# A change to a kernel

A Trainium2 kernel in Tile. Each change is traced through the code before it is run; then its result is given, and at the end why.

## The reference

~~~python
import jax, jax.numpy as jnp
from jax import lax
import numpy as np
D_MODEL = 1024
BATCH = 1
SEQ = 2048
DEPTH = 1
CHUNK = 64
HEAD_DIM = 64
N_HEADS_A = 8
N_HEADS_B = 8
D_A = N_HEADS_A * HEAD_DIM
D_B = N_HEADS_B * HEAD_DIM
D_MIX = D_A + D_B
N_LEFT_CHUNKS = 8
BAND_CHUNKS = N_LEFT_CHUNKS + 1
REL_CLIP = 128
Q_BLOCK = 128
D_FF = 2816
CONV_WIDTH = 3
LN_EPS = 1e-5
DEEPNORM_ALPHA = (2.0 * DEPTH) ** 0.25
DEEPNORM_BETA = (8.0 * DEPTH) ** -0.25
PROJ_COLS = 3 * D_A + N_HEADS_A + 3 * D_B
SPLITS = (D_A, 2 * D_A, 3 * D_A, 3 * D_A + N_HEADS_A,
          3 * D_A + N_HEADS_A + D_B, 3 * D_A + N_HEADS_A + 2 * D_B)
kernel_name = "hymba_style_fox_chunkband_convffn_deepnorm"
def layer_norm(x, g, b):
    xf = x.astype(jnp.float32)
    mu = jnp.mean(xf, axis=-1, keepdims=True)
    var = jnp.mean(jnp.square(xf - mu), axis=-1, keepdims=True)
    y = (xf - mu) * lax.rsqrt(var + LN_EPS)
    return (y * g.astype(jnp.float32) + b.astype(jnp.float32)).astype(x.dtype)
def split_heads(t, n_heads):
    b, s, _ = t.shape
    return t.reshape(b, s, n_heads, HEAD_DIM).transpose(0, 2, 1, 3)
def forgetting_attention(q, k, v, log_f):
    b, h, s, d = q.shape
    n_blk = s // Q_BLOCK
    cum = jnp.cumsum(log_f.astype(jnp.float32), axis=-1)
    q_blocks = q.reshape(b, h, n_blk, Q_BLOCK, d).transpose(2, 0, 1, 3, 4)
    c_blocks = cum.reshape(b, h, n_blk, Q_BLOCK).transpose(2, 0, 1, 3)
    starts = jnp.arange(n_blk, dtype=jnp.int32) * Q_BLOCK
    k_pos = jnp.arange(s, dtype=jnp.int32)
    scale = d ** -0.5
    def one_block(args):
        qb, cb, start = args
        logits = jnp.einsum('bhqd,bhkd->bhqk', qb, k).astype(jnp.float32) * scale
        logits = logits + cb[..., :, None] - cum[..., None, :]
        q_pos = start + jnp.arange(Q_BLOCK, dtype=jnp.int32)
        causal = k_pos[None, :] <= q_pos[:, None]
        logits = jnp.where(causal, logits, -jnp.inf)
        p = jax.nn.softmax(logits, axis=-1)
        return jnp.einsum('bhqk,bhkd->bhqd', p.astype(v.dtype), v)
    out = lax.map(one_block, (q_blocks, c_blocks, starts))
    return out.transpose(1, 2, 0, 3, 4).reshape(b, h, s, d)
def chunked_band_attention(q, k, v, rel_bias):
    b, h, s, d = q.shape
    n_c = s // CHUNK
    band = BAND_CHUNKS * CHUNK
    qc = q.reshape(b, h, n_c, CHUNK, d)
    pad = ((0, 0), (0, 0), (N_LEFT_CHUNKS, 0), (0, 0), (0, 0))
    kp = jnp.pad(k.reshape(b, h, n_c, CHUNK, d), pad)
    vp = jnp.pad(v.reshape(b, h, n_c, CHUNK, d), pad)
    band_idx = np.arange(n_c)[:, None] + np.arange(BAND_CHUNKS)[None, :]
    k_band = kp[:, :, band_idx].reshape(b, h, n_c, band, d)
    v_band = vp[:, :, band_idx].reshape(b, h, n_c, band, d)
    dist = (N_LEFT_CHUNKS * CHUNK + np.arange(CHUNK)[:, None]) - np.arange(band)[None, :]
    rel_idx = np.clip(dist, -REL_CLIP, REL_CLIP) + REL_CLIP
    bias = rel_bias.astype(jnp.float32)[:, rel_idx]
    valid = (np.arange(n_c)[:, None] + np.arange(band)[None, :] // CHUNK) >= N_LEFT_CHUNKS
    logits = jnp.einsum('bhcqd,bhckd->bhcqk', qc, k_band).astype(jnp.float32) * (d ** -0.5)
    logits = logits + bias[None, :, None, :, :]
    logits = jnp.where(valid[None, None, :, None, :], logits, -jnp.inf)
    p = jax.nn.softmax(logits, axis=-1)
    out = jnp.einsum('bhcqk,bhckd->bhcqd', p.astype(v.dtype), v_band)
    return out.reshape(b, h, s, d)
def token_mixer(x, w_in, b_forget, rel_bias, w_out):
    b, s, _ = x.shape
    proj = x @ w_in
    q_a, k_a, v_a, f_a, q_b, k_b, v_b = jnp.split(proj, SPLITS, axis=-1)
    log_f = jax.nn.log_sigmoid((f_a + b_forget).astype(jnp.float32)).transpose(0, 2, 1)
    y_a = forgetting_attention(split_heads(q_a, N_HEADS_A), split_heads(k_a, N_HEADS_A),
                               split_heads(v_a, N_HEADS_A), log_f)
    y_b = chunked_band_attention(split_heads(q_b, N_HEADS_B), split_heads(k_b, N_HEADS_B),
                                 split_heads(v_b, N_HEADS_B), rel_bias)
    y = jnp.concatenate([y_a, y_b], axis=1)
    y = y.transpose(0, 2, 1, 3).reshape(b, s, D_MIX)
    return y @ w_out
def conv_ffn(x, w_up, conv_w, conv_b, w_down):
    s = x.shape[1]
    u = x @ w_up
    u_pad = jnp.pad(u, ((0, 0), (CONV_WIDTH - 1, 0), (0, 0)))
    u = sum(u_pad[:, j:j + s, :] * conv_w[j] for j in range(CONV_WIDTH)) + conv_b
    value, gate = jnp.split(u, 2, axis=-1)
    return (value * jax.nn.gelu(gate)) @ w_down
def setup_inputs(seed: int = 0) -> dict:
    key = jax.random.key(seed)
    ks = jax.random.split(key, 16)
    f32 = jnp.float32
    x = jax.random.normal(ks[0], (BATCH, SEQ, D_MODEL), f32)
    col_scale = np.ones((PROJ_COLS,), np.float32)
    col_scale[2 * D_A:3 * D_A] = DEEPNORM_BETA
    col_scale[SPLITS[5]:] = DEEPNORM_BETA
    w_in = jax.random.normal(ks[1], (DEPTH, D_MODEL, PROJ_COLS), f32) * (D_MODEL ** -0.5) * jnp.asarray(col_scale)
    b_forget = jax.random.uniform(ks[2], (DEPTH, N_HEADS_A), f32, 2.0, 5.0)
    rel_bias = jax.random.normal(ks[3], (DEPTH, N_HEADS_B, 2 * REL_CLIP + 1), f32) * 0.5
    w_out = jax.random.normal(ks[4], (DEPTH, D_MIX, D_MODEL), f32) * (D_MIX ** -0.5) * DEEPNORM_BETA
    ln1_g = 1.0 + 0.05 * jax.random.normal(ks[5], (DEPTH, D_MODEL), f32)
    ln1_b = 0.02 * jax.random.normal(ks[6], (DEPTH, D_MODEL), f32)
    w_up = jax.random.normal(ks[7], (DEPTH, D_MODEL, 2 * D_FF), f32) * (D_MODEL ** -0.5)
    conv_w = jax.random.normal(ks[8], (DEPTH, CONV_WIDTH, 2 * D_FF), f32) * (CONV_WIDTH ** -0.5)
    conv_b = 0.02 * jax.random.normal(ks[9], (DEPTH, 2 * D_FF), f32)
    w_down = jax.random.normal(ks[10], (DEPTH, D_FF, D_MODEL), f32) * (D_FF ** -0.5) * DEEPNORM_BETA
    ln2_g = 1.0 + 0.05 * jax.random.normal(ks[11], (DEPTH, D_MODEL), f32)
    ln2_b = 0.02 * jax.random.normal(ks[12], (DEPTH, D_MODEL), f32)
    return {"x": x, "w_in": w_in, "b_forget": b_forget, "rel_bias": rel_bias, "w_out": w_out,
            "ln1_g": ln1_g, "ln1_b": ln1_b, "w_up": w_up, "conv_w": conv_w, "conv_b": conv_b,
            "w_down": w_down, "ln2_g": ln2_g, "ln2_b": ln2_b}
def reference(x, w_in, b_forget, rel_bias, w_out, ln1_g, ln1_b, w_up, conv_w, conv_b,
              w_down, ln2_g, ln2_b):
    for l in range(DEPTH):
        mix = token_mixer(x, w_in[l], b_forget[l], rel_bias[l], w_out[l])
        x = layer_norm(DEEPNORM_ALPHA * x + mix, ln1_g[l], ln1_b[l])
        ffn = conv_ffn(x, w_up[l], conv_w[l], conv_b[l], w_down[l])
        x = layer_norm(DEEPNORM_ALPHA * x + ffn, ln2_g[l], ln2_b[l])
    return x
_drawn_inputs = setup_inputs
def setup_inputs(seed=0):
    import zlib
    import numpy as np
    out = dict(_drawn_inputs(seed))
    spreads = {}
    factors = {'rel_bias': 7.119, 'conv_b': 6.395, 'ln2_b': 2.892}
    for name, (base, spread) in spreads.items():
        noise = np.random.default_rng([zlib.crc32(name.encode()), seed]).standard_normal(out[name].shape)
        drawn = base * np.exp(spread * noise) if base else spread * noise
        out[name] = __import__('jax').numpy.asarray(drawn.astype(out[name].dtype))
    for name, factor in factors.items():
        out[name] = (out[name] * factor).astype(out[name].dtype)
    return out
~~~

## The kernel

This version passes the check below. Parts that the changes do not touch are left out, as marked.

~~~python
import collections
import itertools
from contextlib import ExitStack
import concourse.bass as bass
import concourse.tile as tile
from concourse import mybir
from concourse._compat import with_exitstack
from concourse.masks import make_identity
F32 = mybir.dt.float32
F32R = mybir.dt.float32r
BF16 = mybir.dt.bfloat16
AF = mybir.ActivationFunctionType
ALU = mybir.AluOpType
AX = mybir.AxisListType
PSUM = bass.MemoryType.PSUM
DRAM = bass.MemoryType.DRAM
P = 128
S = 2048
D = 1024
KT = D // P
HD = 64
NP = 8
CH = 512
HS = S // 2
NCH = S // CH
TQ = CH // P
D_FF = 2816
NF = D_FF // P
BAND = 640
MROW = 96
ALPHA = 2.0 ** 0.25
EPS = 1e-5
SCALE = HD ** -0.5
NEG = -1e30
LOWEST = -3e38
PT = 3
RATE1, RATE2 = 1.2, 0.78
KV, NKB, NSUM = 5, 7, 4
DLY_E = 8
VAT = (1, 1)
WFREE = 8
LAG_P = 3
HP = 1
LAG_S = 4
LAG_R = 14
UNIT = 1.0
UNITB = 1.0
DACC, YB = 3, 1
SLOTS_A, SLOTS_B = 56, 44
HELD = 8
UP_ORDER = (1, 6, 7, 5, 2, 3, 4)
UP_SUMS = {6: ((1, 0),), 7: ((2, 1),), 5: ((1, 1), (3, 2)), 2: ((0, 0),), 3: ((1, 1),), 4: ((2, 2),)}
ADD, SUB = ALU.add, ALU.subtract
DOWN = {
    1: ((0, 0), (1, 1), ADD, (0, 0), (1, 1), ADD, ((1, 1, ADD), (0, 0, ADD))),
    2: ((1, 0), (1, 1), ADD, (0, 0), None, None, ((1, 0, ADD), (1, 1, SUB))),
    3: ((0, 0), None, None, (0, 1), (1, 1), SUB, ((0, 1, ADD), (1, 1, ADD))),
    4: ((1, 1), None, None, (1, 0), (0, 0), SUB, ((0, 0, ADD), (1, 0, ADD))),
    5: ((0, 0), (0, 1), ADD, (1, 1), None, None, ((0, 0, SUB), (0, 1, ADD))),
    6: ((1, 0), (0, 0), SUB, (0, 0), (0, 1), ADD, ((1, 1, ADD),)),
    7: ((0, 1), (1, 1), SUB, (1, 0), (1, 1), ADD, ((0, 0, ADD),)),
}
DOWN_ORDER = (
    ((3,), ((0, 1), (1, 1)), ((0, 1), (1, 1)), ()),
    ((6,), ((0, 0),), ((0, 0), (0, 1)), ()),
    ((1,), ((1, 0),), ((0, 0), (1, 1)), ()),
    ((2, 4), (), ((0, 0), (1, 0)), ((1, 0),)),
    ((5,), (), ((1, 1),), ((0, 0),)),
    ((7,), (), ((1, 0), (1, 1)), ((0, 1), (1, 1))),
)
AHEAD_L, AHEAD_P, RESERVE = 5, 2, 16
DLY_V, DLY_R, DLY_Z = 24, 16, 16
TURN = 2
BIAS = 3
UPFIX = 0
GELUS = 2
YT, YK = 0.6, 0.44
FPOS = 2, 4, 6, 8
XPOS = 8, 5, 3, 1
def f32(ap):
    return ap.bitcast(F32)
@with_exitstack
def hymba_layer(
    ctx: ExitStack,
    tc: tile.TileContext,
    x: bass.AP,
    xT: bass.AP,
    w_qk: bass.AP,
    w_v: bass.AP,
    w_f: bass.AP,
    b_f: bass.AP,
    band: bass.AP,
    band_t: bass.AP,
    w_out: bass.AP,
    ln1: bass.AP,
    w_up: bass.AP,
    conv: bass.AP,
    w_down: bass.AP,
    ln2: bass.AP,
    out: bass.AP,
):
    nc = tc.nc
    def tl(pool, shape, dt, tag, bufs=None):
        return pool.tile(shape, dt, tag=tag, name=tag, bufs=bufs)
    consts = ctx.enter_context(tc.tile_pool(name="consts", bufs=1))
    dram = ctx.enter_context(tc.tile_pool(name="dram", bufs=1, space=DRAM))
    ident = tl(consts, [P, P], F32, "ident")
    make_identity(nc, ident)
    ident_b = tl(consts, [P, P], BF16, "ident_b")
    nc.vector.tensor_copy(ident_b, ident)
    ident_r = tl(consts, [P, P], F32R, "ident_r")
    nc.vector.tensor_copy(ident_r, ident)
    causal_b = tl(consts, [P, P], BF16, "causal_b")
    nc.gpsimd.memset(causal_b, 0.0)
    nc.gpsimd.affine_select(
        out=causal_b, in_=causal_b, compare_op=ALU.is_ge, fill=NEG,
        base=0, pattern=[[-1, P]], channel_multiplier=1,
    )
    causal_t = tl(consts, [P, 2 * P], BF16, "causal_t")
    nc.gpsimd.memset(causal_t, 0.0)
# ... lines 121 to 131 left out
    for s in range(2):
# ... lines 133 to 136 left out
        nc.vector.tensor_copy(r, o)
        ones_s.append(r)
    sel = tl(consts, [4, P], F32R, "sel")
    sel_f = tl(consts, [4, P], F32, "sel_f")
# ... lines 141 to 155 left out
    cum_d = tl(dram, [8, 2, S], F32, "cum_d")
    sum_d = tl(dram, [NP, NCH, 2, CH], F32, "sum_d")
    rec_d = tl(dram, [NP, NCH, 2, 2, CH], F32, "rec_d")
    y_d = tl(dram, [NP, P, S], F32, "y_d")
    x1_d = tl(dram, [S, D], F32, "x1_d")
    h_d = tl(dram, [NF, P, S], F32, "h_d")
    x1t_d = tl(dram, [NCH, KT, P, CH], F32, "x1t_d")
    halo = tl(consts, [P, 2, NF, 2], F32, "halo")
    cw = tl(consts, [P, 2, NF, 4], F32, "cw")
    nc.sync.dma_start(cw, conv)
    def split(hi, lo, src, hi_eng, lo_eng):
        if hi_eng is nc.scalar:
            nc.scalar.activation(hi, src, AF.Copy)
        else:
            hi_eng.tensor_copy(hi, src)
        lo_eng.tensor_tensor(lo, src, f32(hi), op=ALU.subtract)
    def mm3(acc, wh, wl, mh, ml, first, last):
        nc.tensor.matmul(acc, wh, mh, start=first, stop=False)
        nc.tensor.matmul(acc, wh, ml, start=False, stop=False)
        nc.tensor.matmul(acc, wl, mh, start=False, stop=last)
    class Slots:
        def __init__(self):
            self.now, self.free, self.held = 0, [], {}
        def add(self, pool, n):
            self.free += [(0, (pool, f"slot{i}")) for i in range(n)]
        def get(self, dt=F32):
            self.now += 1
            pool, tag = slot = self.free.pop(0)[1]
            tile = tl(pool, [P, CH], dt, tag)
            self.held[id(tile)] = slot, tile
            return tile
        def put(self, *tiles, delay=0):
            self.free += [(self.now + delay, self.held.pop(id(t))[0]) for t in tiles]
            self.free.sort(key=lambda x: x[0])
    class Banks:
        def __init__(self):
            self.pools, self.n = [], 0
        def add(self, pool, n):
            self.pools += [pool] * n
            self.n = 0
        def get(self):
            self.n += 1
            return tl(self.pools[(self.n - 1) % len(self.pools)], [P, CH], F32, "acc")
    class Choice:
        def __init__(self):
            self.dve = self.pool = 0.0
        def spend(self, dve):
            self.dve += dve
        def fixed(self, eng):
            if eng is nc.vector:
                self.dve += 0.6
            else:
                self.pool += 1.23
            return eng
        def engine(self):
            if self.dve + 0.6 <= self.pool + 1.23 + BIAS:
                self.dve += 0.6
                return nc.vector
            self.pool += 1.23
            return nc.gpsimd
        def tick(self, t):
            self.dve, self.pool = max(0.0, self.dve - t), max(0.0, self.pool - t)
    choice = Choice()
    def load_weights(src, mem):
        raws = [mem.get() for _ in range(2)]
        for n in range(2):
            half = f32(raws[n]).rearrange("p (k m) -> p k m", m=P)
            nc.sync.dma_start(half, src[:, KT // 2 * n : KT // 2 * (n + 1)])
        return raws
    def split_weights(raws, mem):
        ws = []
        for raw in raws:
            ws.append((mem.get(F32R), mem.get(F32R)))
            split(*ws[-1], f32(raw), nc.scalar, nc.gpsimd)
            mem.put(raw)
        return ws
    def weights(src, mem):
        return split_weights(load_weights(src, mem), mem)
    def part(ws, k):
        ks = slice(k % (KT // 2) * P, (k % (KT // 2) + 1) * P)
        return [w[:, ks] for w in ws[k // (KT // 2)]]
    def run_all(work):
        for _ in work:
            pass
    class Stream:
        def __init__(self, work):
            self.work, self.length = work, 0.0
        def step(self):
            t = next(self.work, None)
            self.length += t or 0.0
            return t is not None
    def weave(a, dense, rate):
        done, start = 0.0, dense.length
        for unit in a:
            done += unit
            while dense.length - start < done * rate and dense.step():
                pass
    def projection(mem, banks, state):
        xs = {}
        def load_tokens(c):
            for k in range(KT):
                raw = mem.get()
                nc.sync.dma_start(raw, xT[:, k, c * CH : (c + 1) * CH])
                xs[k, c] = mem.get(F32R), mem.get(F32R)
                split(*xs[k, c], raw, nc.scalar, nc.vector)
                mem.put(raw)
# ... lines 262 to 304 left out
        ahead = weights(w_qk[0, 0], mem)
# ... lines 306 to 365 left out
    def attention_pools(st):
        side = "right"
        def pool(name, bufs, space=bass.MemoryType.SB):
            return st.enter_context(tc.tile_pool(name=name, bufs=bufs, space=space, side=side))
        yp, pp, sm, qp = pool("a_y", 1), pool("a_p", 3), pool("a_sm", 4), pool("a_q", 2)
        kv, cst = pool("a_kv", KV), pool("a_cst", 1)
        ps = pool("a_ps", 2, PSUM), pool("a_pt", 2, PSUM), pool("a_py", YB, PSUM)
        KB = []
        for n in range(NKB):
            t = tl(cst, [P, CH], F32R, f"kb{n}")
            nc.gpsimd.memset(f32(t[HD:P]), 0.0)
            nc.gpsimd.memset(f32(t[MROW : MROW + 1]), 1.0)
            KB.append(t)
        QB = []
        for n in range(2):
            t = tl(cst, [P, CH], F32R, f"qb{n}")
            nc.vector.memset(f32(t[HD:P]), 0.0)
            nc.vector.memset(f32(t[HD : HD + 2]), 1.0)
            QB.append(t)
        return yp, pp, sm, qp, kv, *ps, KB, QB
    def attention(pools, chunks, ready):
        yp, pp, sm, qp, kv, ps_s, ps_t, ps_y, KB, QB = pools
        loads = 0
        steps = 0
# ... lines 390 to 420 left out
        def maxima(p, s, c, head, qs):
# ... lines 422 to 425 left out
            KR = HD + 2
# ... lines 427 to 470 left out
        def logits(p, s, c, head, qs, acc, n, j):
            fox = p < 4
            qa, qb = qs
            KM = MROW + 1
# ... lines 475 to 509 left out
        def join(s, y, yt):
            hs = slice(HD * s, HD * s + HD)
            sw = tl(yp, [P, CH], F32, "sw", 1)
            nc.scalar.activation(sw[hs], y[HD - HD * s : P - HD * s], AF.Copy)
            nc.vector.tensor_tensor(yt[hs], y[hs], sw[hs], op=ALU.add)
# ... lines 515 to 533 left out
        def scale(p, c, yt):
            rr = tl(yp, [4, CH], F32R, "row", 1)
            nc.sync.dma_start(f32(rr), rec_d[p, c].rearrange("s l t -> (s l) t"))
            rb = tl(ps_s, [P, CH], F32, "sc")
            nc.tensor.matmul(rb, sel, rr, start=True, stop=True)
            nc.vector.tensor_tensor(yt, rb, yt, op=ALU.mult)
            nc.sync.dma_start(y_d[p, :, c * CH : (c + 1) * CH], yt)
        work = [(p, s, c) for p in range(NP) for s in range(2) for c in chunks]
# ... lines 542 to 544 left out
        later = []
# ... lines 546 to 560 left out
        def run_later(until):
            while later and later[0][0] <= until:
                later.pop(0)[1]()
        def defer(lag, fn):
            later.append((now + lag, fn))
            later.sort(key=lambda x: x[0])
        def weigh(y, v, ph, pl, w, first, last):
            nc.tensor.matmul(y[:, w], v, ph, start=first, stop=False)
            nc.tensor.matmul(y[:, w], v, pl, start=False, stop=last)
        def close(p, s, c, y, acc):
            if s == 0:
                yts[p, c] = tl(yp, [P, CH], F32, "yt", 3)
                sums[p, c] = acc
            join(s, y, yts[p, c])
            if s == 1:
                defer(LAG_S, lambda: finish(p, c, (sums[p, c], acc)))
                defer(LAG_R, lambda: scale(p, c, yts[p, c]))
        hd, qs, ahead = start(0)
        run_all(ahead)
        for i, (p, s, c) in enumerate(work):
# ... lines 581 to 592 left out
            for n, j in enumerate(order):
                run_later(now)
                tile_of = logits(p, s, c, hd, qs, acc, n, j)
                last = n == len(order) - 1
                defer(LAG_P, lambda y=y, t=tile_of, n=n, last=last: weigh(y, *t, n == 0, last))
                if last:
                    defer(LAG_P, lambda p=p, s=s, c=c, y=y, acc=acc: close(p, s, c, y, acc))
                while done * len(order) < pieces * (n + 1):
                    next(ahead, None)
                    done += 1
                now += 1
                yield UNIT if p < 4 else UNITB
            run_all(ahead)
            hd, qs = nhd, nqs
        while later:
            now += 1
            run_later(now)
    class Step:
        def __init__(self, load, prepare, multiply, slots, time):
            self.load, self.prepare, self.multiply = load, prepare, multiply
            self.slots, self.time = slots, time
    def out_steps(c, mem, zp, banks, state, done):
        cs = slice(c * CH, (c + 1) * CH)
        ys, before = [], []
        def turn(m, z0):
            z, stt = state["z"], state["stt"]
            zt = f32(z0)
            tps = banks.get()
            for t in range(TQ):
                nc.tensor.transpose(tps[:, t * P : t * P + P], zt[:, t * P : t * P + P], ident)
            mem.put(z0)
            j, d = m // 4, m % 4 * P
            for t in range(TQ):
                nc.scalar.activation(f32(z[t][j])[:, d : d + P], tps[:, t * P : t * P + P], AF.Copy)
                if m % 4 == 3:
                    nc.vector.bn_stats(stt[:, t, j], f32(z[t][j]))
        def product_step(m):
            ws = []
            def load():
                if m == 0:
                    for k in range(KT):
                        ys.append(mem.get())
                        nc.sync.dma_start(ys[k], y_d[k, :, cs])
                ws.extend(load_weights(w_out[m], mem))
            def prepare():
                ws[:] = split_weights(ws, mem)
                if m == 0:
                    for k, raw in enumerate(ys):
                        ys[k] = mem.get(F32R), mem.get(F32R)
                        split(*ys[k], raw, nc.scalar, nc.vector)
                        mem.put(raw)
            def multiply():
                if m == 0:
                    state["z"] = [[mem.get() for _ in range(2)] for _ in range(TQ)]
                    state["stt"] = tl(zp, [P, TQ, 2, 6], F32, "bn", 2)
                acc = banks.get()
                for k in range(KT):
                    mm3(acc, *part(ws, k), *ys[k], k == 0, k == KT - 1)
                    yield 0.65
                    if before and k == TURN:
                        turn(*before.pop())
                        yield 0.4
                mem.put(*sum(ws, ()))
                z0 = mem.get()
                zt = f32(z0)
                nc.sync.dma_start(zt, xT[:, m, cs])
                nc.vector.scalar_tensor_tensor(zt, zt, ALPHA, acc, op0=ALU.mult, op1=ALU.add)
                before.append((m, z0))
                if m == KT - 1:
                    mem.put(*sum(ys, ()))
                    turn(*before.pop())
                    yield 0.4
                    done()
            return Step(load, prepare, multiply, 3 if m else 19, 5.4)
        return [product_step(m) for m in range(KT)]
    def scale_add(z, scale, bias, eng):
        if eng is nc.vector:
            nc.vector.scalar_tensor_tensor(z, z, scale, bias, op0=ALU.mult, op1=ALU.add)
        else:
            nc.scalar.activation(z, z, AF.Copy, scale=scale)
            eng.tensor_tensor(z, z, bias, op=ALU.add)
    def out_norm(c, mem, zp, banks, sink, gains, state):
        z = state["z"]
        mv = tl(zp, [P, TQ, 2], F32, "mv", 2)
        sd = tl(zp, [P, TQ], F32, "sd", 2)
        for t in range(TQ):
            nc.vector.bn_aggr(mv[:, t], state["stt"][:, t])
        nc.scalar.activation(sd, mv[:, :, 1], AF.Sqrt, bias=eps_t)
        nc.vector.reciprocal(sd, sd)
        for t in range(TQ):
            for j in range(2):
                zj = f32(z[t][j])
                nc.vector.scalar_tensor_tensor(zj, zj, mv[:, t, 0:1], f32(gains[j]), op0=ALU.subtract, op1=ALU.mult)
                scale_add(zj, sd[:, t : t + 1], f32(gains[2 + j]), nc.gpsimd if j else nc.vector)
                r0 = c * CH + t * P
                nc.sync.dma_start(x1_d[r0 : r0 + P, CH * j : CH * j + CH], zj)
            yield YT
        for k in range(KT):
            tps = banks.get()
            for t in range(TQ):
                zk = f32(z[t][k // 4])[:, k % 4 * P : k % 4 * P + P]
                nc.tensor.transpose(tps[:, t * P : t * P + P], zk, ident)
            z0 = mem.get()
            zt = f32(z0)
            nc.scalar.activation(zt, tps, AF.Copy)
            sink(k, zt)
            mem.put(z0)
            if k % 4 == 3:
                mem.put(*(z[t][k // 4] for t in range(TQ)))
            yield YK
    def convolve(v, src, s, f, before):
        w0, w1, w2, cb = (cw[:, s, f, n : n + 1] for n in range(4))
        nc.scalar.activation(v, src, AF.Identity, bias=cb, scale=w2)
        nc.vector.scalar_tensor_tensor(v[:, 1:], src[:, : CH - 1], w1, v[:, 1:], op0=ALU.mult, op1=ALU.add)
        nc.vector.scalar_tensor_tensor(v[:, 2:], src[:, : CH - 2], w0, v[:, 2:], op0=ALU.mult, op1=ALU.add)
        if before is not None:
            nc.vector.scalar_tensor_tensor(v[:, 0:2], before, w0, v[:, 0:2], op0=ALU.mult, op1=ALU.add)
            nc.vector.scalar_tensor_tensor(v[:, 0:1], before[:, 1:2], w1, v[:, 0:1], op0=ALU.mult, op1=ALU.add)
    def gate(f, c, value, g, mem):
        nc.scalar.activation(f32(g), f32(g), AF.Gelu_apprx_tanh)
        nc.vector.tensor_mul(f32(value), f32(value), f32(g))
        nc.sync.dma_start(h_d[f, :, c * CH : (c + 1) * CH], f32(value))
        mem.put(value, g, delay=DLY_V)
    class Pipeline:
        def __init__(self, mem, steps, chores):
            self.mem, self.steps, self.chores = mem, steps, chores
            self.loaded = self.prepared = 0
        def ahead(self, i):
            steps = self.steps
            while self.loaded < min(len(steps), i + AHEAD_L + 1):
                need = steps[self.loaded].slots
                if self.loaded > i + AHEAD_P and len(self.mem.free) < need + RESERVE:
                    break
                steps[self.loaded].load()
                self.loaded += 1
            while self.prepared < min(self.loaded, i + AHEAD_P + 1):
                steps[self.prepared].prepare()
                self.prepared += 1
        def run(self):
            for i, step in enumerate(self.steps):
                self.ahead(i)
                choice.tick(step.time)
                run_all(step.multiply() or ())
                if self.chores:
                    self.chores.popleft()()
            while self.chores:
                self.chores.popleft()()
    def nothing():
        pass
    def ffn_up2(ca, fs, mem, banks):
        HK = KT // 2
        xs = {}
        before, steps = [], []
        def subtract(o, x, y):
            choice.engine().tensor_tensor(f32(o), f32(x), f32(y), op=ALU.subtract)
        def tokens_step(k):
            b = {}
            def load():
                for n in UP_ORDER:
                    xs[n, k] = mem.get(F32R), mem.get(F32R)
                for i in range(2):
                    for q in range(2):
                        b[i, q] = mem.get()
                        nc.sync.dma_start(f32(b[i, q]), x1t_d[ca + q, HK * i + k])
            def prepare():
                t1, t2, t3, t4 = ts = [mem.get() for _ in range(4)]
                subtract(t1, b[0, 1], b[0, 0])
                subtract(t2, b[1, 1], t1)
                subtract(t3, b[1, 1], b[0, 1])
                subtract(t4, b[1, 0], t2)
                for n, src in zip((1, 6, 7, 5, 2, 3, 4), (b[0, 0], t2, t3, t1, b[1, 0], b[1, 1], t4)):
                    split(*xs[n, k], f32(src), nc.scalar, choice.engine())
                mem.put(*b.values(), *ts)
            return Step(load, prepare, nothing, 22, 0)
        def half(src):
            return src.rearrange("p (k m) -> p k m", m=P)
        def outputs(f, r):
            choice.spend(7.7)
            c = [[f32(r[2 * i + j]) for j in range(2)] for i in range(2)]
            for q in range(2):
                vs = []
                for s in range(2):
                    last = c[s][0][:, CH - 2 :] if q else halo[:, s, f] if ca else None
                    vs.append(mem.get())
                    convolve(f32(vs[s]), c[s][q], s, f, last)
                gate(f, ca + q, *vs, mem)
            if ca + 2 < NCH:
                for s in range(2):
                    nc.vector.tensor_copy(halo[:, s, f], c[s][1][:, CH - 2 :])
            mem.put(*r.values(), delay=DLY_R)
        def block_steps(f):
            a, s, r = {}, {}, {}
            def weight_sum(o, x, y, op):
                if o not in s:
                    s[o] = mem.get()
                choice.engine().tensor_tensor(f32(s[o]), f32(x), f32(y), op=op)
                return s[o]
            operand = {
                1: lambda: a[0, 0],
                6: lambda: weight_sum(2, weight_sum(1, a[1, 0], a[1, 1], ALU.add), a[0, 0], ALU.subtract),
                7: lambda: weight_sum(3, a[0, 0], a[1, 0], ALU.subtract),
                5: lambda: s[1],
                2: lambda: a[0, 1],
                3: lambda: weight_sum(2, a[0, 1], s[2], ALU.subtract),
                4: lambda: a[1, 1],
            }
            def last_used(n):
                used = {7: (a, (0, 0), a, (1, 0), s, 3), 5: (s, 1), 3: (a, (0, 1), s, 2), 4: (a, (1, 1))}.get(n, ())
                return [d[i] for d, i in zip(used[::2], used[1::2])]
            def product_step(n):
                ops = []
                def load():
                    if n == UP_ORDER[0]:
                        for i in range(2):
                            for j in range(2):
                                a[i, j] = mem.get()
                                nc.sync.dma_start(half(f32(a[i, j])), w_up[f, :, i, HK * j : HK * j + HK])
                def prepare():
                    src = operand[n]()
                    ops.extend((mem.get(F32R), mem.get(F32R)))
                    split(*ops, f32(src), nc.scalar, choice.fixed(nc.gpsimd) if UPFIX else choice.engine())
                    mem.put(*last_used(n))
                def multiply():
                    acc = banks.get()
                    for k in range(HK):
                        ks = slice(P * k, P * k + P)
                        mm3(acc, *(o[:, ks] for o in ops), *xs[n, k], k == 0, k == HK - 1)
                    mem.put(*ops)
                    if f == fs[-1]:
                        mem.put(*(o for k in range(HK) for o in xs[n, k]))
                    if n == 1:
                        r[0] = mem.get()
                        nc.scalar.activation(f32(r[0]), acc, AF.Copy)
                    for o, u in UP_SUMS.get(n, ()):
                        choice.spend(0.65)
                        if o not in r:
                            r[o] = mem.get()
                        nc.vector.tensor_tensor(f32(r[o]), acc, f32(r[u]), op=ALU.add)
                    if n == UP_ORDER[-1]:
                        outputs(f, r)
                return Step(load, prepare, multiply, 4, 2.6)
            return [product_step(n) for n in UP_ORDER]
        return [tokens_step(k) for k in range(HK)], [x for f in fs for x in block_steps(f)]
    def ffn_down2(ca, mem, zp, banks, gains, later, end):
        HF = NF // 2
        h, w, zs, accs = {}, {}, {}, {}
        done = set()
        stt = [tl(zp, [P, TQ, 2, 6], F32, "bn2", 4) for _ in range(2)]
        def residual(i, j):
            for t in range(TQ):
                z = zs[i, j, t] = mem.get()
                r0 = (ca + i) * CH + t * P
                nc.sync.dma_start(f32(z), x1_d[r0 : r0 + P, CH * j : CH * j + CH])
        def combine(u, v, op, eng):
            src, tmp = f32(u), []
            if v is not None:
                tmp = [mem.get()]
                src = f32(tmp[0])
                choice.engine().tensor_tensor(src, f32(u), f32(v), op=op)
            hi, lo = mem.get(F32R), mem.get(F32R)
            split(hi, lo, src, nc.scalar, choice.fixed(eng))
            mem.put(*tmp)
            return hi, lo
        def add(n, t):
            for i, j, op in DOWN[n][6]:
                z = f32(zs[i, j, t])
                scale = 1.0 if (i, j, t) in done else ALPHA
                done.add((i, j, t))
                choice.spend(0.66)
                nc.vector.scalar_tensor_tensor(z, z, scale, accs[n, t], op0=ALU.mult, op1=op)
        def finish(i, ts):
            mv = tl(zp, [P, TQ, 2], F32, "mv2", 2)
            sd = tl(zp, [P, TQ], F32, "sd2", 2)
            for t in ts:
                for j in range(2):
                    choice.spend(0.6)
                    nc.vector.bn_stats(stt[i][:, t, j], f32(zs[i, j, t]))
                nc.vector.bn_aggr(mv[:, t], stt[i][:, t])
                yield
            tt = slice(ts[0], ts[-1] + 1)
            nc.scalar.activation(sd[:, tt], mv[:, tt, 1], AF.Sqrt, bias=eps_t)
            nc.vector.reciprocal(sd[:, tt], sd[:, tt])
            for t in ts:
                for j in range(2):
                    z = f32(zs[i, j, t])
                    nc.vector.scalar_tensor_tensor(z, z, mv[:, t, 0:1], f32(gains[j]),
                                                   op0=ALU.subtract, op1=ALU.mult)
                    choice.spend(0.7)
                    eng = nc.vector if len(ts) == 1 else choice.engine()
                    scale_add(z, sd[:, t : t + 1], f32(gains[2 + j]), eng)
                    r0 = (ca + i) * CH + t * P
                    nc.sync.dma_start(out[r0 : r0 + P, CH * j : CH * j + CH], z)
                    mem.put(zs[i, j, t], delay=DLY_Z)
                yield
        held = []
        def product_step(g, k, n):
            ns, blocks, rows, used = DOWN_ORDER[g]
            (i0, j0), u2, aop, (k0, l0), v2, bop, _ = DOWN[n]
            ops = []
            def load():
                for i, j in ((i0, j0), u2) if u2 else ((i0, j0),):
                    if (i, j, k) not in h:
                        h[i, j, k] = mem.get()
                        cs = slice((ca + i) * CH, (ca + i + 1) * CH)
                        nc.sync.dma_start(f32(h[i, j, k]), h_d[HF * j + k, :, cs])
                if n == ns[0]:
                    for i, j in rows:
                        w[g, k, i, j] = mem.get()
                        r0 = (HF * i + k) * P
                        nc.sync.dma_start(f32(w[g, k, i, j]), w_down[r0 : r0 + P, CH * j : CH * j + CH])
            def prepare():
                ops.extend(combine(h[i0, j0, k], u2 and h[(*u2, k)], aop, nc.vector))
                ops.extend(combine(w[g, k, k0, l0], v2 and w[(g, k, *v2)], bop, nc.gpsimd))
                if n == ns[-1]:
                    mem.put(*(w.pop((g, k, *b)) for b in rows), *(h.pop((*b, k)) for b in used))
            def multiply():
                if k == 0:
                    for t in range(TQ):
                        accs[n, t] = banks.get()
                    if n == ns[0]:
                        for i, j in blocks:
                            residual(i, j)
                        if ns == (5,):
                            later(finish(1, range(TQ)), 2 * TQ + 1)
                hold = end and ns == (7,) and k >= HF - HELD
                if hold:
                    held.append(ops)
                for t in range(TQ):
                    sl = slice(t * P, t * P + P)
                    if not hold:
                        mm3(accs[n, t], *(o[:, sl] for o in ops[:2]), *ops[2:], k == 0, k == HF - 1)
                    elif k == HF - 1:
                        for o in held:
                            mm3(accs[n, t], o[0][:, sl], o[1][:, sl], *o[2:], False, o is ops)
                    if k == HF - 1:
                        add(n, t)
                        if hold:
                            run_all(finish(0, [t]))
                if not hold:
                    mem.put(*ops)
                if k == HF - 1 and ns == (7,) and not end:
                    later(finish(0, range(TQ)), 2 * TQ + 1)
            return Step(load, prepare, multiply, 4, 2.6)
        return [product_step(g, k, n) for g, o in enumerate(DOWN_ORDER) for k in range(HF) for n in o[0]]
    with ExitStack() as st:
        small = st.enter_context(tc.tile_pool(name="small", bufs=1))
        zp = small
        mem, banks = Slots(), Banks()
        mem.add(st.enter_context(tc.tile_pool(name="d_s", bufs=1)), SLOTS_A)
        banks.add(st.enter_context(tc.tile_pool(name="d_ps", bufs=DACC, space=PSUM)), DACC)
        bf_t = tl(small, [8, 1], F32, "bf_t")
        nc.sync.dma_start(bf_t, b_f)
        gains = []
        def to_dram(c):
            return lambda k, zt: nc.sync.dma_start(x1t_d[c, k], zt)
        state = {"groups": 0}
        def dense_work():
            yield from projection(mem, banks, state)
            for n in range(4):
                gains.append(mem.get())
                src = ln1[n // 2, n % 2 * CH : n % 2 * CH + CH]
                nc.sync.dma_start(gains[n], src.partition_broadcast(P))
            for c in range(2):
                part = {}
                for step in out_steps(c, mem, zp, banks, part, nothing):
                    step.load()
                    step.prepare()
                    yield from step.multiply()
                yield from out_norm(c, mem, zp, banks, to_dram(c), gains, part)
        dense = Stream(dense_work())
        def projected(groups):
            while state["groups"] < groups:
                dense.step()
        with ExitStack() as inner:
            projected(1)
            pools = attention_pools(inner)
            weave(attention(pools, [0, 1], lambda p: projected(p // 2 + 1)), dense, RATE1)
            weave(attention(pools, [2, 3], lambda p: projected(4 + p // 2 + 1)), dense, RATE2)
        while dense.step():
            pass
        side = dict(side="right")
        mem.add(st.enter_context(tc.tile_pool(name="r_s", bufs=1, **side)), SLOTS_B)
        banks.add(st.enter_context(tc.tile_pool(name="r_ps", bufs=8 - DACC, space=PSUM, **side)), 8 - DACC)
        chores = collections.deque()
        def later(work, n):
            chores.extend([lambda: next(work, None)] * n)
        def load_norms():
            for n in range(4):
                nc.sync.dma_start(f32(gains[n]), ln2[n // 2, n % 2 * CH : n % 2 * CH + CH].partition_broadcast(P))
        def normed(c, state):
            def done():
                later(out_norm(c, mem, zp, banks, to_dram(c), gains, state), KT + TQ + 1)
                if c == NCH - 1:
                    chores.append(load_norms)
            return done
        first, up01 = ffn_up2(0, range(NF), mem, banks)
        second, up23 = ffn_up2(2, range(NF), mem, banks)
        outs = []
        for c in range(2, NCH):
            state = {}
            outs.append(out_steps(c, mem, zp, banks, state, normed(c, state)))
        for n, i in enumerate(FPOS):
            outs[0].insert(i, first[n])
        down01 = ffn_down2(0, mem, zp, banks, gains, later, False)
        for n, i in zip(range(4), XPOS):
            down01.insert(len(down01) - i, second[n])
        down23 = ffn_down2(2, mem, zp, banks, gains, later, True)
        work = Pipeline(mem, outs[0] + up01 + outs[1] + down01 + up23 + down23, chores)
        work.run()
def _pack(inputs):
    import numpy as np
    g = {k: np.asarray(v) for k, v in inputs.items()}
    x = g["x"][0]
    w_in = g["w_in"][0]
    nA = 3 * 512 + 8
    cols = {
        0: (0, 512, 1024),
        1: (nA, nA + 512, nA + 1024),
    }
    def kt(w):
        return w.reshape(KT, P, w.shape[1]).transpose(1, 0, 2)
    w_qk = np.stack([
        np.stack([kt(w_in[:, cols[p // 4][j] + P * (p % 4) :][:, :P]) for j in range(2)])
        for p in range(NP)
    ])
    w_v = np.stack([kt(w_in[:, cols[i][2] + 256 * j :][:, :256]) for i in range(2) for j in range(2)])
    w_f = kt(w_in[:, 1536:1544])
    d = (BAND - P) + np.arange(P)[:, None] - np.arange(BAND)[None, :]
    band = g["rel_bias"][0][:, np.clip(d, -128, 128) + 128]
    d = np.arange(2 * P)[None, :] - np.arange(P)[:, None]
    band_t = g["rel_bias"][0][:, np.clip(d, -128, 128) + 128]
    w_up = g["w_up"][0].reshape(KT, P, 2, NF, P).transpose(3, 1, 2, 0, 4)
    conv = np.concatenate([g["conv_w"][0], g["conv_b"]], axis=0)
    conv = conv.reshape(4, 2, NF, P).transpose(3, 1, 2, 0)
    arrays = {
        "x": x,
        "xT": kt(x.T),
        "w_qk": w_qk,
        "w_v": w_v,
        "w_f": w_f,
        "b_f": g["b_forget"][0][:, None],
        "band": band,
        "band_t": band_t,
        "w_out": g["w_out"][0].reshape(KT, P, KT, P).transpose(2, 1, 0, 3),
        "ln1": np.concatenate([g["ln1_g"], g["ln1_b"]], axis=0),
        "w_up": w_up,
        "conv": conv,
        "w_down": g["w_down"][0],
        "ln2": np.concatenate([g["ln2_g"], g["ln2_b"]], axis=0),
    }
    return {k: np.ascontiguousarray(v) for k, v in arrays.items()}
def kernel(**inputs):
    import concourse.bacc as bacc
    from concourse.bass_utils import run_bass_kernel_spmd
    nc = bacc.Bacc("TRN2", target_bir_lowering=False, num_devices=1)
    arrays, args = {}, []
    for name, a in _pack(inputs).items():
        arrays[f"in_{name}_dram"] = a
        args.append(
            nc.dram_tensor(f"in_{name}_dram", a.shape, mybir.dt.from_np(a.dtype), kind="ExternalInput").ap()
        )
    args.append(nc.dram_tensor("out_dram", (S, D), F32, kind="ExternalOutput").ap())
    with tile.TileContext(nc) as tc:
        hymba_layer(tc, *args)
    r = run_bass_kernel_spmd(nc, [arrays], core_ids=[0])
    return r.results[0]["out_dram"].reshape(1, S, D)
~~~

## The check

Each version is built for the chip and then run in the instruction-level simulator with its race detector on. The run must end, and the outputs must be finite and agree with the reference within bounds. A version can fail by a data race, a semaphore race, a deadlock, NaN or inf, wrong values, a read of memory that it has not written, or a refusal by the build. The simulator fills memory that was never written with NaN and refuses most reads of bytes that still belong to an earlier tile. Tile gives a tile its slot at its first write; tiles of one tag take their slots in the order in which the code first writes them, while other ready work may be reordered; a deadlock over slots is found when the kernel is built. The race detector takes semaphore waits and drains, with what follows from them, as order. Queue order serves between TensorE's matmuls and transposes, except in the row-tile case below; on another engine it does not order a compute instruction's write after an earlier compute instruction's read, whatever the distance. It also counts as data races, when nothing orders them, two engines on one PSUM bank and 32-partition quadrant, reads included; two matmuls from different row tiles of one tiling mode into one bank and quadrant; and two Pool instructions in which different Q7 cores both read or both write the same 16 partitions, the cores being counted from each operand's start partition. A wait on an engine's compute instruction covers its earlier compute instructions. Most reads of SBUF or PSUM bytes last written under another tensor's name are refused, padding included.

## Change 1, to the kernel above

~~~diff
--- before.py
+++ after.py
@@ -46,7 +46,7 @@
 UNIT = 1.0
 UNITB = 1.0
 DACC, YB = 3, 1
-SLOTS_A, SLOTS_B = 56, 44
+SLOTS_A, SLOTS_B = 54, 46
 HELD = 8
 UP_ORDER = (1, 6, 7, 5, 2, 3, 4)
 UP_SUMS = {6: ((1, 0),), 7: ((2, 1),), 5: ((1, 1), (3, 2)), 2: ((0, 0),), 3: ((1, 1),), 4: ((2, 2),)}
@@ -75,7 +75,8 @@
 UPFIX = 0
 GELUS = 2
 YT, YK = 0.6, 0.44
-FPOS = 2, 4, 6, 8
+FPOS = 5, 6, 7, 8
+OLEAD = 8
 XPOS = 8, 5, 3, 1
 def f32(ap):
     return ap.bitcast(F32)
@@ -733,8 +734,9 @@
                 self.ahead(i)
                 choice.tick(step.time)
                 run_all(step.multiply() or ())
-                if self.chores:
-                    self.chores.popleft()()
+                for _ in range(2 if i < 7 else 1):
+                    if self.chores:
+                        self.chores.popleft()()
             while self.chores:
                 self.chores.popleft()()
     def nothing():
@@ -946,6 +948,19 @@
         def to_dram(c):
             return lambda k, zt: nc.sync.dma_start(x1t_d[c, k], zt)
         state = {"groups": 0}
+        beats = 0
+        chores = collections.deque()
+        def later(work, n):
+            chores.extend([lambda: next(work, None)] * n)
+        def load_norms():
+            for n in range(4):
+                nc.sync.dma_start(f32(gains[n]), ln2[n // 2, n % 2 * CH : n % 2 * CH + CH].partition_broadcast(P))
+        def normed(c, state):
+            def done():
+                later(out_norm(c, mem, zp, banks, to_dram(c), gains, state), KT + TQ + 1)
+                if c == NCH - 1:
+                    chores.append(load_norms)
+            return done
         def dense_work():
             yield from projection(mem, banks, state)
             for n in range(4):
@@ -954,11 +969,17 @@
                 nc.sync.dma_start(gains[n], src.partition_broadcast(P))
             for c in range(2):
                 part = {}
-                for step in out_steps(c, mem, zp, banks, part, nothing):
+                for step in out_steps(c, mem, zp, banks, part, normed(c, part)):
                     step.load()
                     step.prepare()
-                    yield from step.multiply()
-                yield from out_norm(c, mem, zp, banks, to_dram(c), gains, part)
+                    for t in step.multiply():
+                        yield t
+                        if chores and not beat(3):
+                            chores.popleft()()
+        def beat(n):
+            nonlocal beats
+            beats += 1
+            return beats % n
         dense = Stream(dense_work())
         def projected(groups):
             while state["groups"] < groups:
@@ -973,31 +994,21 @@
         side = dict(side="right")
         mem.add(st.enter_context(tc.tile_pool(name="r_s", bufs=1, **side)), SLOTS_B)
         banks.add(st.enter_context(tc.tile_pool(name="r_ps", bufs=8 - DACC, space=PSUM, **side)), 8 - DACC)
-        chores = collections.deque()
-        def later(work, n):
-            chores.extend([lambda: next(work, None)] * n)
-        def load_norms():
-            for n in range(4):
-                nc.sync.dma_start(f32(gains[n]), ln2[n // 2, n % 2 * CH : n % 2 * CH + CH].partition_broadcast(P))
-        def normed(c, state):
-            def done():
-                later(out_norm(c, mem, zp, banks, to_dram(c), gains, state), KT + TQ + 1)
-                if c == NCH - 1:
-                    chores.append(load_norms)
-            return done
         first, up01 = ffn_up2(0, range(NF), mem, banks)
         second, up23 = ffn_up2(2, range(NF), mem, banks)
         outs = []
         for c in range(2, NCH):
             state = {}
             outs.append(out_steps(c, mem, zp, banks, state, normed(c, state)))
+        outs = outs[0] + outs[1]
+        lead = outs[:OLEAD]
         for n, i in enumerate(FPOS):
-            outs[0].insert(i, first[n])
+            lead.insert(n + i, first[n])
         down01 = ffn_down2(0, mem, zp, banks, gains, later, False)
         for n, i in zip(range(4), XPOS):
             down01.insert(len(down01) - i, second[n])
         down23 = ffn_down2(2, mem, zp, banks, gains, later, True)
-        work = Pipeline(mem, outs[0] + up01 + outs[1] + down01 + up23 + down23, chores)
+        work = Pipeline(mem, lead + up01 + outs[OLEAD:] + down01 + up23 + down23, chores)
         work.run()
 def _pack(inputs):
     import numpy as np
~~~

### Trace

1. The diff, hunk by hunk.
   - `SLOTS_A, SLOTS_B` 56/44 becomes 54/46: the tags of pools `d_s` and `r_s`.
   - `FPOS` becomes 5, 6, 7, 8, and `OLEAD = 8` is new: places of the token steps that read `x1t_d`.
   - `Pipeline.run` pops two chores after steps 0 to 6, and one afterwards.
   - `chores`, `later`, `load_norms` and `normed` move above `dense_work`; `beats` and `beat` are new.
   - `dense_work` hands `normed(c, part)` to `out_steps` for chunks 0 and 1, pops a chore on every third beat, and no longer runs `yield from out_norm(...)`. This touches z slots, tags "bn", "mv" and "sd", tag "acc", `x1_d` and `x1t_d`.
   - `outs` is flattened; `lead` takes eight steps with `lead.insert(n + i, first[n])`, and the rest follow `up01`.

2. Space. A slot is [128, 512] F32, 2 KiB per partition. 54 + 46 = 100, the same total as 56 + 44, and 4 KiB less while attention is open. No growth anywhere.

3. Do 54 slots suffice for the dense phase? `self.free.pop(0)` on an empty list would stop the build. Worst overlap in chunk 1: gains 4, ys pairs 16, weight pairs 4, chunk 1 z 8, chunk 0 z 8, one z0 of the step and one of the chore. That is 42, under 54. The peak of `projection` is in left-out lines (projection) and cannot be formed.

4. Names and closures. `beat` uses `nonlocal beats`, bound in `hymba_layer`, and is defined before the generator first runs. `normed(c, part)` receives c and the dict as arguments, so each `out_norm` keeps its own z and stt. `load_norms` is queued only for c == 3, after that chunk's norm, so ln1 gains stay for chunks 0 to 3.

5. PSUM in the dense phase. `banks` has three "acc" buffers. In one step: acc takes one buffer, a chore's tps after the third yield another, `turn` the third, and a chore after the sixth yield wants one again while acc lacks k = 6 and 7. Can this lock up? The new tps waits for a release if none of the three is free; acc's remaining matmuls write a tile that already has its slot and depend on nothing in the chore, so they are ready work and may go first. Acc's reader is the `scalar_tensor_tensor` into a z0 whose slot comes from the front of a free list with 18 or more entries, not from the chore's just-returned z0. No cycle appears.

6. Does chunk 0's norm finish inside chunk 1's steps? Each multiply yields 8 times, plus one turn for m > 0, plus one at the end of m = 7: 8 + 63 + 1 = 72 yields, 24 third beats. `later` queued KT + TQ + 1 = 13 chores. All run, so `x1t_d[0, 0..7]` is written in code before the pipeline.

7. And chunk 1's norm? At m = 7, `multiply` does `turn(...)`, `yield 0.4`, then `done()`. The chore pop in `dense_work` sits after each yield, and `done()` comes after the last one; the generator then ends, and so does the c loop. Thus 13 chores enter the deque with none run. `while dense.step(): pass` pops nothing further. The old `yield from out_norm` that wrote chunk 1 before the pipeline is gone. At `work.run()` nothing has written `x1t_d[1, *]`.

8. The new list. Lead starts as out0..out7. Inserts at 0+5 = 5, 1+6 = 7, 2+7 = 9 and 3+8 = 11 give: out0-4 at 0-4, tok0 at 5, out5 at 6, tok1 at 7, out6 at 8, tok2 at 9, out7 at 10, tok3 at 11.

9. When would the chores write what tok0 reads? Its load does
   `nc.sync.dma_start(f32(b[i, q]), x1t_d[ca + q, HK * i + k])` with ca = 0, k = 0: pieces [0,0], [1,0], [0,4], [1,4]. In `out_norm`, calls 1 to 4 end at `yield YT`; call 5 runs sink k = 0 and call 9 runs sink k = 4. With two chores per step, call 5 falls after step 2 and call 9 after step 4. At its multiply place, step 5, tok0 would be in time.

10. But is the load issued at step 5? `Pipeline.ahead(i)` loads `while self.loaded < min(len(steps), i + AHEAD_L + 1)`. With i = 0 and AHEAD_L = 5 the bound is 6, so steps 0 to 5 are candidates before any multiply and before the first pop.

11. Can the reserve test hold it back? It breaks when `self.loaded > i + AHEAD_P and len(self.mem.free) < need + RESERVE`. For tok0: 5 > 2 is true; need + RESERVE = 22 + 16 = 38. Held at the start: 4 gains and chunk 1's 8 z, so 88 of 100 are free. Loads of out0 to out4 take 10 + 2 + 2 + 2 + 2 = 18, leaving 70. Even if unseen projection code kept something, it had to fit beside 42 in 54, so at most 12: at least 58 stay free. 58 is not below 38, and the load goes out in `ahead(0)`.

12. So the DMAs from `x1t_d[1, 0]` and `x1t_d[1, 4]` are traced with zero chunk 1 chores run. Dependencies come from access history in code order: the later `x1t_d[1, 0]` store becomes a write after this read and cannot go ahead of it. No earlier store to that region exists under this name or any other. Every schedule reads bytes never written, which the simulator holds as NaN.

13. Tok1 at position 7 is a candidate in `ahead(2)`, with four chores run; it reads [1,1] and [1,5], whose sinks are calls 6 and 10, so it is early too. Tok2 at 9 can load in `ahead(4)` after eight chores; [1,6] needs call 11, early if the reserve allows.

14. The "bn" ring has two buffers: chunk 2's stt follows chunk 0's, whose reads are all earlier in code. Chunk 1's stt keeps the other until `bn_aggr`. Closed. Chunk 3's out steps follow `up01`, and chunk 3 is first read through `second`, near the end of `down01`, well after 13 chores.

15. Weighing. The only certain fault is the early load of tok0: DRAM region `x1t_d[1, 0]` read before its producer in code. Races do not arise, since read and later store are ordered; slots and banks close. The same bytes would next appear as NaN in `subtract(t1, b[0, 1], b[0, 0])`, but the read of unwritten memory comes first. The forecast is a failure by an unwritten read, with NaN as its close relative.

Verdict before the run: it reads memory that it has not written, or goes out of bounds (chance of passing: 4 in 100).

### Result

The version produced NaN or inf.

~~~text
NonfiniteError: x1t_d_112 has 65536 nan elements, 100%
~~~

## Trying a fix

Steps 10 to 12 found this fault: `ahead(0)` loads tok0 before chunk 1's norm stores. In the message, `x1t_d_112` is `x1t_d`, and 65536 = 128 × 512 NaN elements, 100%, match one unwritten piece. Loading must wait for each piece's store; tok1 and tok2 too.

~~~diff
--- before.py
+++ after.py
@@ -610,4 +610,5 @@
             run_later(now)
     class Step:
+        needs = ()
         def __init__(self, load, prepare, multiply, slots, time):
             self.load, self.prepare, self.multiply = load, prepare, multiply
@@ -722,4 +723,6 @@
             steps = self.steps
             while self.loaded < min(len(steps), i + AHEAD_L + 1):
+                if not written.issuperset(steps[self.loaded].needs):
+                    break
                 need = steps[self.loaded].slots
                 if self.loaded > i + AHEAD_P and len(self.mem.free) < need + RESERVE:
@@ -766,5 +769,7 @@
                     split(*xs[n, k], f32(src), nc.scalar, choice.engine())
                 mem.put(*b.values(), *ts)
-            return Step(load, prepare, nothing, 22, 0)
+            step = Step(load, prepare, nothing, 22, 0)
+            step.needs = [(ca + q, HK * i + k) for i in range(2) for q in range(2)]
+            return step
         def half(src):
             return src.rearrange("p (k m) -> p k m", m=P)
@@ -946,6 +951,10 @@
         nc.sync.dma_start(bf_t, b_f)
         gains = []
+        written = set()
         def to_dram(c):
-            return lambda k, zt: nc.sync.dma_start(x1t_d[c, k], zt)
+            def sink(k, zt):
+                nc.sync.dma_start(x1t_d[c, k], zt)
+                written.add((c, k))
+            return sink
         state = {"groups": 0}
         beats = 0
~~~

Ten chores run before `ahead(5)`, so tok0 and tok1 then have their pieces; tok2 and tok3 have theirs by `ahead(6)`, ahead of their places. Every token read follows its store in code. Holding loads back also delays out5, which still loads and is prepared before step 6. By the printed lines the free slots bottom out near three, around tok3. A hidden later fault in the reshuffled order is the remaining risk; a pass is likely. Chance of passing: 86 in 100.

The patched version passed the check.

The pass confirms that holding each token load in `ahead` until its stores are in the code cures the fault; the patched version was not run on a chip. Chores popped between steps stay. Given up is some look-ahead: steps behind a held token, such as out5, wait too. `second` gets the same test. In the cause, "tok1 and tok2 too" overstates: by the printed counts the reserve already held tok2.

## Why change 1 failed

The rule that decides the case is in `Pipeline.ahead`: a load is issued up to `AHEAD_L` steps before its place, so a store made by a chore has to come before that step in the code. Until the change, `yield from out_norm(...)` in `dense_work` wrote both chunks before the pipeline began.

A chip would be harmed too: the later store cannot supply an earlier read, so stale DRAM bytes enter the product (not run).

The trace in hindsight. The forecast named the right fault, but step 15 expected it to be reported as an unwritten read, and the check reported it as NaN. Steps 7, 10 and 11 decided it.

Step 5 is false in "acc lacks k = 6 and 7": once the turn has yielded, the sixth yield follows k = 4, so 5, 6 and 7 remain. It is also false on where the pops fall: chunk 1's first step has eight yields, so in the next steps, of nine yields each, the third beats follow the first, fourth and seventh yields. The chore that takes the fourth "acc" tile comes after the fourth, when k = 3 to 7 remain. The build closed all the same.

Step 6 is false in "24 third beats": `chores and not beat(3)` calls `beat` only while the deque holds something, so 39 beats empty it at the 13th third beat. Its conclusion that all 13 chores of chunk 0 run stands.

Step 13 is false on tok1 in `ahead(2)`. By the printed counts 33 slots are free, under 38, so the reserve bars it until `ahead(4)`. By then eight chores have run and only [1, 5] is missing. So step 15's "only certain fault" omits that read; the patched version covers it too. The reserve keeps tok2 back until its pieces are stored.

Step 3 left the peak of `projection` open. The run got past it.

To carry over. When a producer is moved from straight-line code into chores popped between pipeline steps, compare the chore that stores each piece with the step at which the look-ahead issues the load, not with the consumer's own place in the list.
